# A change to a kernel

A Trainium2 kernel in raw Bass for eight cores. Each change is traced through the code before it is run; then its result is given, and at the end why.

## The inputs

From the reference program:

~~~python
D_MODEL = 1024
BATCH = 8
SEQ = 2048
DEPTH = 1
CHUNK = 64
N_MEM = 256
HEAD_DIM = 64
D_MIX = D_MODEL
FOX_HEADS = D_MIX // 2 // HEAD_DIM
CHK_HEADS = D_MIX // 2 // HEAD_DIM
D_FOX = FOX_HEADS * HEAD_DIM
D_CHK = CHK_HEADS * HEAD_DIM
LEFT_CHUNKS = 8
BAND = (LEFT_CHUNKS + 1) * CHUNK
MAX_REL = 128
N_REL = 2 * MAX_REL + 1
Q_BLOCK = 128
MEM_HEADS = 4
MEM_HEAD_DIM = D_MODEL // MEM_HEADS
D_FF = 4 * D_MODEL
EPS = 1e-6
D_IN = 3 * D_FOX + FOX_HEADS + 3 * D_CHK
def setup_inputs(seed: int = 0) -> dict:
    key = jax.random.key(seed)
    ks = jax.random.split(key, 24)
    f32 = jnp.float32
    def w(k, shape, fan_in):
        return jax.random.normal(k, shape, f32) * fan_in ** -0.5
    def gain(k, n):
        return 1.0 + 0.05 * jax.random.normal(k, (DEPTH, n), f32)
    return {
        'x': jax.random.normal(ks[0], (BATCH, SEQ, D_MODEL), f32),
        'mem': jax.random.normal(ks[1], (BATCH, N_MEM, D_MODEL), f32),
        'w_in': w(ks[2], (DEPTH, D_MODEL, D_IN), D_MODEL),
        'b_fgt': 3.0 + 0.1 * jax.random.normal(ks[3], (DEPTH, FOX_HEADS), f32),
        'rel_bias': 0.2 * jax.random.normal(ks[4], (DEPTH, CHK_HEADS, N_REL), f32),
        'g_fox_out': gain(ks[5], D_FOX),
        'g_chk_out': gain(ks[6], D_CHK),
        'w_out': w(ks[7], (DEPTH, D_MIX, D_MODEL), D_MIX),
        'g_mix_pre': gain(ks[8], D_MODEL),
        'g_mix_post': gain(ks[9], D_MODEL),
        'g_mem_kv': gain(ks[10], D_MODEL),
        'w_mq': w(ks[11], (DEPTH, D_MODEL, D_MODEL), D_MODEL),
        'w_mk': w(ks[12], (DEPTH, D_MODEL, D_MODEL), D_MODEL),
        'w_mv': w(ks[13], (DEPTH, D_MODEL, D_MODEL), D_MODEL),
        'w_mo': w(ks[14], (DEPTH, D_MODEL, D_MODEL), D_MODEL),
        'g_mem_pre': gain(ks[15], D_MODEL),
        'g_mem_post': gain(ks[16], D_MODEL),
        'w_ff1': w(ks[17], (DEPTH, D_MODEL, D_FF), D_MODEL),
        'w_ff2': w(ks[18], (DEPTH, D_FF, D_MODEL), D_FF),
        'g_ff_pre': gain(ks[19], D_MODEL),
        'g_ff_post': gain(ks[20], D_MODEL),
    }
~~~

## The kernel

This version passes the check below. Parts that the changes do not touch are left out, as marked.

~~~python
import numpy as np
from contextlib import ExitStack
import concourse.bass as bass
import concourse.mybir as mybir
from concourse.bass_utils import run_bass_kernel_spmd
F32 = mybir.dt.float32
BF16 = mybir.dt.bfloat16
AF = mybir.ActivationFunctionType
ALU = mybir.AluOpType
EPS = 1e-6
S_TOK = 2048
D = 1024
NSB = 4
D_IN = 3080
NW = 3
BANKS = {"first": {"L": (0, 1), "S": (2, 3, 4, 5)},
         "middle": {"L": (0, 1, 2, 3), "S": (4, 5), "F": (0, 1, 2, 3)},
         "last": {"L": (4, 5, 6, 7), "S": (4, 5), "F": (0, 1, 2, 3)}}
GROUPS = [("fq", 0), ("fk", 512), ("fv", 1024), ("cq", 1544), ("ck", 2056), ("cv", 2568)]
def host_consts():
    c = np.zeros((128, 896), np.float32)
    i = np.arange(128)
# ... lines 23 to 32 left out
def rel_layout(rel):
    p, q = np.arange(128)[:, None], np.arange(128)[None, :]
    idx = np.concatenate([128 - p + q, np.minimum(256 - p + q, 256)], axis=1)
    return np.ascontiguousarray(rel[:, idx].transpose(1, 0, 2))
def attn_items(I, kind):
    if kind == "fox":
        return [(e, j) for j in range(4 * I + 4) for e in range(2)]
    jl = list(range(max(0, 4 * I - 4), 4 * I + 4))
    first = max(4 * I - 1, 0)
    jl.remove(first)
    return [(e, j) for j in [first] + jl for e in range(2)]
def attn_cols(I, kind, j):
    if kind == "fox":
        return max(j - 4 * I, 0) * 128, 512
    lo, hi = max(j, 4 * I), min(j + 4, 4 * I + 3)
    return (lo - 4 * I) * 128, (hi - 4 * I + 1) * 128
def attn_masks(I, kind, j):
    if kind == "fox":
        r = j - 4 * I
        return [(r * 128, 128, "tri", 0)] if r >= 0 else []
    lo, hi = max(j, 4 * I), min(j + 4, 4 * I + 3)
    out = []
    near = [a for a in (j, j + 1) if lo <= a <= hi]
    if near:
        out.append(((near[0] - 4 * I) * 128, 128 * len(near), "E01", (near[0] - j) * 128))
    if lo <= j + 4 <= hi:
        out.append(((j + 4 - 4 * I) * 128, 128, "m4", 0))
    return out
def attention(J):
    flat = []
    for kind in ("fox", "chk"):
        for m in range(4):
            js = [j for e, j in attn_items(J, kind) if e == 0]
            flat += [(kind, m, j, j == js[-1]) for j in js]
    ahead = 2 if J == 0 else 1
    slots, later = [], []
    for i in range(len(flat) + ahead):
        units, hold, extra = [], 0, []
        before = flat[i - ahead] if i >= ahead else None
        cur = flat[i] if i < len(flat) else None
        if before:
            kind, m, j, last = before
            units += [("sb", J, kind, m, e, j) for e in range(2)]
            if last:
                if kind == "chk":
                    units += [u for us in later for u in us]
                    later = []
                units.append(("nm", J, kind, m))
                hold = 2 if J else 1
        if cur:
            units += [("sa", J, cur[0], cur[1], e, cur[2]) for e in range(2)]
        if before and before[3]:
            if kind == "fox":
                extra = [("pj", J, "cq", m)]
                if m == 3:
                    later = [[("sq", J, kind, 0), ("sq", J, kind, 1)], [("sq", J, kind, 2), ("sq", J, kind, 3)],
                             [("gf", J, kind)], [("gd", J, kind, 0), ("gd", J, kind, 1)], [("gd", J, kind, 2), ("gd", J, kind, 3)]]
            else:
                later.append([("sq", J, kind, m)])
        elif later:
            units += later.pop(0)
        slots.append((units, hold, extra))
    later += [[("gf", J, "chk")], [("gd", J, "chk", 0), ("gd", J, "chk", 1)], [("gd", J, "chk", 2), ("gd", J, "chk", 3)]]
    return slots, later
def site_beats(I, site, nxt, fill):
    def op(t, h):
        return ("op", I, site, t, h)
    ob = [("ob", I, site, t) for t in range(4)]
    xa = [("xa", nxt, I, t) for t in range(4)]
    xb = [("xb", nxt, I, t) for t in range(4)]
    tr = [("tr", nxt, I, t) for t in range(4)]
    beats = [[op(0, 0)], [op(0, 1)], [ob[0], op(1, 0)], [xa[0], op(1, 1)], [xb[0], ob[1], op(2, 0)], [tr[0], xa[1], op(2, 1)],
             [xb[1], ob[2], op(3, 0)], [tr[1], xa[2], op(3, 1)]]
    border = [[xb[2], ob[3]] + fill[0:1], [tr[2], xa[3]] + fill[1:2], [xb[3]] + fill[2:3], [tr[3]] + fill[3:4]]
    return [(0.6, b) for b in beats] + [(0.8 if fill else 1.4, b) for b in border]
def front_beats(I):
    J = I + 1
    beats = []
    fill = {name: [("pj", J, name, c) for c in range(4)] if J < NSB else [] for name in ("fv", "ck", "cv")}
    if I < 0:
        x1 = [[("xa", "mix", 1, c), ("xb", "mix", 1, c)] for c in range(4)]
        t1 = [[("tr", "mix", 1, c)] for c in range(4)]
        ck, cv = fill["ck"], fill["cv"]
        beats += [(1.0, x1[0] + [ck[0]]), (1.0, x1[1] + [ck[1]]), (1.3, t1[0] + [ck[2]]), (1.3, x1[2] + t1[1] + [ck[3]]),
                  (1.0, x1[3] + [cv[0]]), (1.3, t1[2] + [("e01",), cv[1]]), (1.3, t1[3] + [cv[2]]), (1.0, [cv[3]])]
        beats += [(0.3, [("fg", 1)])] + [(1.0, [("pj", 1, "fk", c)]) for c in range(2)] + [(0.2, [("cs", 1)])]
        beats += [(1.0, [("pj", 1, "fk", c)]) for c in range(2, 4)]
        beats += [(1.0, [("xa", "kv", 0, mt), ("xb", "kv", 0, mt), ("pj", 1, "fv", mt)]) for mt in range(2)]
        beats += [(1.0, [("pj", 1, "fv", 2), ("tr", "kv", 0, 0)]), (1.0, [("pj", 1, "fv", 3), ("tr", "kv", 0, 1)])]
        beats += [(0.5, [("kk", dc)]) for dc in range(8)]
        return beats
    beats += [(1.0, ([("fo", I - 1, 3)] if c == 0 and I else []) + [u]) for c, u in enumerate(fill["ck"])]
    beats += site_beats(I, "mix", "mem", fill["cv"])
    beats += [(1.0, [("q", I, dc)]) for dc in range(4)] + [(0.5, [("ms", I, 0)])]
    beats += [(1.0, [("q", I, dc)]) for dc in range(4, 6)] + [(0.5, [("ms", I, 1)])]
    beats += [(1.0, [("q", I, dc)]) for dc in range(6, 8)] + [(0.5, [("ms", I, 2)]), (0.8, [("mp", I, 0)]), (0.5, [("ms", I, 3)])]
    beats += [(0.8, [("mp", I, hd)]) for hd in range(1, 4)]
    return beats + site_beats(I, "mem", "ff", [])
def f1_beats(I):
    beats = []
    for f in range(32):
        units = []
        if I + 2 < NSB and f in (2, 6, 10, 14):
            units += [("xa", "mix", I + 2, f // 4), ("xb", "mix", I + 2, f // 4)]
        if I + 2 < NSB and f in (4, 8, 12, 16):
            units += [("tr", "mix", I + 2, f // 4 - 1)]
        beats.append((1.0, units + [("f1", I, f)]))
    return beats
def f2_beats(I):
    beats = []
    for half in range(2):
        for kg in range(4):
            for t in range(4):
                units = [("f2", I, half, kg, t)]
                if half == 1 and kg == 3 and t:
                    units.append(("fo", I, t - 1))
                beats.append((1.0, units))
    return beats
def merge(slots, beats):
    out = []
    rate = len(slots) / sum(w for w, _ in beats)
    due, hold, at = 1.0, 0, 0
    for w, units in beats:
        while due >= 1.0 and hold <= 0 and at < len(slots):
            own, hold, extra = slots[at]
            out += own + extra
            hold -= len(extra)
            at += 1
            due -= 1.0
        out += units
        hold -= 1
        due += rate * w
    for units, _, extra in slots[at:]:
        out += units + extra
    return out
def projections(J):
    fq, fk, fv = [[("pj", J, name, c) for c in range(4)] for name in ("fq", "fk", "fv")]
    if J == 1:
        vv = [("vv", mt, h) for h in range(2) for mt in range(2)]
        return [("phase", "middle")] + fq + [("bi", J)] + vv
    return ([("ones",)] if J == 2 else []) + [("fg", J), fq[0], fq[1], ("cs", J), fq[2], fq[3]] + fk[0:2] + [("bi", J)] + fk[2:4] + fv
def schedule():
    seq = []
    for t in range(4):
        seq += [("xa", "mix", 0, t), ("xb", "mix", 0, t), ("tr", "mix", 0, t)]
    later = []
    for J in range(NSB):
        pos = dict(zip((2, 6, 8, 10), later))
        for i, u in enumerate(projections(J)):
            seq += pos.pop(i, []) + [u]
        seq += [u for units in pos.values() for u in units]
        slots, later = attention(J)
        I = J - 1
        beats = front_beats(I)
        if I >= 0:
            beats = (f2_beats(I - 1) if I else []) + beats + f1_beats(I)
        seq += merge(slots, beats)
    I = NSB - 1
    rest = [(1.0, units) for units in later]
    for w, units in front_beats(I):
        rest.append((0.5 if units[-1][0] == "op" else 1.5 if w == 1.4 else 0.6, units))
    sums = [(units, 0, []) for _, units in f2_beats(I - 1)]
    seq += [("phase", "last")] + [u for units, _, _ in sums[:3] for u in units] + merge(sums[3:], rest) + [("fo", I - 1, 3)]
    for _, units in f1_beats(I) + f2_beats(I):
        seq += units
    return seq + [("fo", I, 3)]
def tables(seq):
    n, top = {}, {}
    bank, bank_before, used, last_done = {}, {}, [-1] * 8, [None] * 8
    phase = "first"
    sums = 0
    tmp, tmp_before, tmps = {}, {}, {}
    slabs, slab_at, slab_end = [], {}, {}
# ... lines 206 to 208 left out
    def signal(name, label):
        top[name] = top.get(name, 0) + 1
        n[name, label] = top[name]
        at[name, label] = here
    def sits(label, done, ring="L"):
        b = min(BANKS[phase][ring], key=lambda x: used[x])
        bank[label], bank_before[label] = b, last_done[b]
        used[b], last_done[b] = len(bank), done
    def holds(kind, size, label, done):
        r = tmps.setdefault(kind, [])
        tmp[label] = len(r) % size
        tmp_before[label] = r[len(r) - size] if len(r) >= size else None
        r.append(done)
    def slab(key, done):
        if key not in slabs:
            slabs.append(key)
        slab_end[key] = done
    for here, u in enumerate(seq):
        k = u[0]
        if k == "phase":
            phase = u[1]
            if phase == "last":
                last_done[6] = last_done[7] = ("dv_nr", (NSB - 1, "chk", 3))
        elif k == "xa":
            xn_no[u[1:]] = len(xn_no)
            signal("ac_xr", u[1:])
        elif k == "xb":
            signal("dv_xn", u[1:])
        elif k == "tr":
            signal("pe_tr", u[1:])
            signal("dv_tr", u[1:])
            sits(u, ("dv_tr", u[1:]))
        elif k in ("kk", "vv", "pj", "q"):
            signal("pe_pj", u)
            both = k in ("kk", "vv") or (k == "pj" and u[2] in ("fq", "fk", "fv"))
            ev[u] = "ac_ev" if both and len(ev) % 2 == 0 else "dv_ev"
            signal(ev[u], u)
            sits(u, (ev[u], u), "S" if sums else "L")
            if k != "pj" or u[2] != "cq" or u[1] == 0:
                key = {"kk": ("k", u[1] // 4), "vv": ("v", u[-1]), "pj": ("in", u[1], u[2] if k == "pj" else 0), "q": ("q", u[1], u[-1] // 4 if k == "q" else 0)}[k]
                slab(key, ("pe_pj", u))
        elif k == "fg":
            signal("pe_fg", u[1])
            signal("dv_fl", u[1])
            signal("ac_gl", u[1])
            signal("dv_fn", u[1])
            sits(u, ("dv_fl", u[1]))
        elif k == "cs":
            signal("pe_cs", u[1])
            signal("dv_cs", u[1])
            sits(u, ("dv_cs", u[1]))
        elif k == "bi":
            signal("dv_bi", u[1])
        elif k == "sa":
            signal("pe_s", u[1:])
            signal("ac_ex", u[1:])
            if attn_masks(u[1], u[2], u[5]):
                signal("dv_mk", u[1:])
            sits(u, ("ac_ex", u[1:]), "S")
            holds(*(("pt", 4) if u[1] else ("pt first", 8)), u[1:], ("pe_pv", u[1:]))
        elif k == "sb":
            signal("pe_pv", u[1:])
        elif k == "nm":
            signal("ac_nr", u[1:])
            signal("dv_nr", u[1:])
            holds("rd", 1, u, ("dv_nr", u[1:]))
        elif k == "sq":
            signal("ac_sq", u[1:])
        elif k == "gf":
            signal("pe_gf", u[1:])
            signal("ac_gr", u[1:])
            sits(u, ("ac_gr", u[1:]), "S")
            holds("lnv", 1, u, ("dv_gd", u[1:] + (3,)))
        elif k == "gd":
            signal("dv_gd", u[1:])
        elif k == "op":
            signal("pe_op", u[1:])
            signal("ac_ps", u[1:])
            signal("dv_pg", u[1:])
            sits(u, ("dv_pg", u[1:]))
            holds("op", 4, u, ("dv_po", u[1:4]))
            slab(("out" if u[2] == "mix" else "mo", u[1], u[4]), ("pe_op", u[1:]))
            if u[4] == 1:
                signal("dv_pa", u[1:4])
        elif k == "ob":
            signal("ac_pr", u[1:])
            signal("dv_po", u[1:])
        elif k == "ms":
            for mt in range(2):
                signal("pe_ms", u[1:] + (mt,))
                signal("ac_me", u[1:] + (mt,))
                sits(u + (mt,), ("ac_me", u[1:] + (mt,)))
        elif k == "mp":
            signal("pe_mn", u[1:])
            signal("ac_mr", u[1:])
            sits(u, ("ac_mr", u[1:]))
            holds("mrd", 2, u, ("dv_mo", u[1:] + (1,)))
            for c in range(2):
                signal("pe_mv", u[1:] + (c,))
                signal("dv_mo", u[1:] + (c,))
                sits(u + (c,), ("dv_mo", u[1:] + (c,)))
        elif k == "f1":
            signal("pe_f1", u[1:])
            signal("ac_rl", u[1:])
            signal("dv_f1", u[1:])
            sits(u, ("ac_rl", u[1:]))
            holds("ff", 2, u, ("dv_f1", u[1:]))
            slab(("f1", u[1], u[2] // 4), ("pe_f1", u[1:]))
        elif k == "f2":
            _, I, half, kg, t = u
            signal("pe_f2", u[1:])
# ... lines 320 to 323 left out
            if kg == 3:
                signal("ac_fs", (I, half, t))
                signal("dv_fg", (I, half, t))
                if half == 1:
                    holds("ff", 2, ("f2", I, half, t), ("dv_fo", (I, t)))
        elif k == "ones":
            signal("dv_ones", 1)
            signal("dv_ones", 2)
        elif k == "fo":
            signal("dv_fa", u[1:])
            signal("ac_fr", u[1:])
# ... lines 335 to 339 left out
    free = [(-1, b, None, 0) for b in range(NW)] + [(at[done], NW, done, 0), (at[done], NW + 1, done, 0), (at[normed], NW + 2, normed, 0)]
    free.append((at[seen], NW + 3, seen, 0))
    ones_after = seen
    for key in slabs:
# ... lines 344 to 346 left out
        slab_at[key] = (b, cnt + 1)
        loads.append((here, len(loads), key, end))
        free.append((at[slab_end[key]], b, slab_end[key], cnt + 1))
        if b == NW + 3:
            ones_after = slab_end[key]
    for J in range(1, NSB):
        for m in range(4):
            end = ("pe_pj", ("pj", J, "cq", m - 1) if m else ("pj", J - 1, "cq", 3))
            loads.append((at[end], len(loads), ("cq", J, m), end))
    loads = [x[2:] for x in sorted(loads)]
    return dict(n=n, names=sorted(top), bank=bank, bank_before=bank_before, tmp=tmp, tmp_before=tmp_before, loads=loads,
                slab_at=slab_at, ones_after=ones_after, xn_no=xn_no, ev=ev)
class Once:
    def __init__(self, eng):
        self.eng = eng
        self.seen = {}
    def wait_ge(self, sem, val):
        if self.seen.get(sem.name, 0) < val:
            self.seen[sem.name] = val
            self.eng.wait_ge(sem, val)
def build():
    nc = bass.Bass("TRN2", target_bir_lowering=False)
    SEQ = schedule()
    T = tables(SEQ)
    n, tmp_of, slab_at = T["n"], T["tmp"], T["slab_at"]
    def din(name, shape):
        return nc.dram_tensor(name, shape, F32, kind="ExternalInput").ap()
# ... lines 374 to 396 left out
    out_d = nc.dram_tensor("out", [S_TOK, D], F32, kind="ExternalOutput").ap()
    es = ExitStack()
    def sb(name, shape, dt):
        return es.enter_context(nc.sbuf_tensor(name, shape, dt))
# ... lines 401 to 410 left out
    GC = dict(mix=0, mem=8, ff=16, kv=24, fox=32, chk=36)
# ... lines 412 to 425 left out
    f32p = [sb(f"f32p{i}", [128, 512], F32) for i in range(2)]
    rd = sb("rd", [128, 512], F32)
    lnv = sb("lnv", [128, 512], F32)
    wcq = sb("wcq", [128, 8, 128], BF16)
# ... lines 430 to 438 left out
    bank = [es.enter_context(nc.psum_tensor(f"bank{i}", [128, 512], F32)) for i in range(8)]
    fv_slots = fv[:].rearrange("p a m e d -> p (a m e d)").rearrange("p (k n) -> p k n", n=512)
    def slots_of(I, slot, cnt):
        return (fv_slots if I == NSB - 1 else arena)[:, slot:slot + cnt, :].rearrange("p a b -> p (a b)")
    def mem_pt(I, hd, mt):
        return slots_of(I, 2 * hd + mt, 1)
    def mem_rd(u):
        return slots_of(u[1], 8 + 2 * tmp_of[u], 2).bitcast(F32)
    def op_tmp(u):
        return slots_of(u[1], 12 + 2 * tmp_of[u], 2).bitcast(F32)
    def xnp(site, I, t):
        no = T["xn_no"][site, I, t]
        return slots_of(0 if site == "mix" else I, (16 if no in (2, 3) else 20) + 2 * (no % 2), 2)
    def arena_f32(slot, cnt):
        return arena[:, slot:slot + cnt, :].rearrange("p a b -> p (a b)").bitcast(F32)
# ... lines 454 to 461 left out
    RT = xresf[:, 2048:4096].rearrange("p (h q) -> p h q", h=8)
# ... lines 463 to 471 left out
    s = {k: es.enter_context(nc.semaphore(k)) for k in T["names"]}
    ac_own = es.enter_context(nc.semaphore("ac_own"))
    dv_own = es.enter_context(nc.semaphore("dv_own"))
    d = {k: es.enter_context(nc.semaphore("d_" + k)) for k in
# ... lines 476 to 478 left out
    def bank_of(label):
        return bank[T["bank"][label]]
    def bcast_row(ap1d, cnt):
        return bass.AP(tensor=ap1d.tensor, offset=0, ap=[[0, 128], [1, cnt]])
    def wview(w):
        return w.rearrange("(kc p) n -> p kc n", p=128)
    w_in_v = wview(w_in_d)
    w2_v = wview(w_ff2_d)
    def slab_src(key):
        kind = key[0]
        if kind == "in":
            c0 = dict(GROUPS)[key[2]]
            return w_in_v[:, :, c0:c0 + 512]
        if kind == "f1":
            return wview(w_ff1_d)[:, :, key[2] * 512:(key[2] + 1) * 512]
        if kind == "f2":
            return w2_v[:, key[3] * 8:(key[3] + 1) * 8, key[2] * 512:(key[2] + 1) * 512]
        w = {"k": w_mk_d, "v": w_mv_d, "out": w_out_d, "q": w_mq_d, "mo": w_mo_d}[kind]
        return wview(w)[:, :, key[-1] * 512:(key[-1] + 1) * 512]
    def gain_row(I, site):
        i = ("mix", "mem", "ff").index(site)
        if I < NSB - 1:
            return gbc, d["gbc"], 16 * (3 * I + i + 1)
        return (gbc, d["gbc"], 16 * (3 * I + 1)) if site == "ff" else (gbc_last, d["gbc_last"], 16 * (i + 1))
    def xr(I, t):
        return (xres_last if I == NSB - 1 else xres)[:, t, :]
    def xs_no(J, t):
        return 4 * J - 4 + t
    def xs_ready(J, t):
        return (d[f"xs{t % 2}"], 16 * (xs_no(J, t) // 2 + 1)) if J else (d[f"xf{t}"], 16)
    def slab_buf(key):
        return wsl[slab_at[key][0]]
    def slab_sem(key):
        return d[f"w{slab_at[key][0]}"], 16 * slab_at[key][1]
    def k_ready(I, kind, m):
        name = "fk" if kind == "fox" else "ck"
        return ("pj", I, name, m)
    def gcol_load(eng, k, dram, cnt):
        src = bass.AP(tensor=dram.tensor, offset=0, ap=[[1, 128], [128, cnt]])
        eng.dma_start(out=gcol[:, GC[k]:GC[k] + cnt], in_=src, allow_slow_non_contiguous=True).then_inc(d["g_" + k], 16)
    def pe_program(eng):
        pe = Once(eng)
        def take_bank(label):
            before = T["bank_before"][label]
            if before is not None:
                pe.wait_ge(s[before[0]], n[before])
            return bank_of(label)
        def mm(out, pairs, first=True, last=True):
            inst = None
            for i, (l, r) in enumerate(pairs):
                inst = eng.matmul(out, lhsT=l, rhs=r, start=(first and i == 0), stop=(last and i == len(pairs) - 1))
            return inst
        def tr(u):
            _, site, I, t = u
            pe.wait_ge(s["dv_xn"], n["dv_xn", u[1:]])
            b = take_bank(u)[:].bitcast(BF16).rearrange("p (c q) -> p c q", c=8)
            xn = xnp(site, I, t)
            inst = None
            for c in range(8):
                inst = eng.transpose(b[:, c, :], xn[:, c * 128:(c + 1) * 128], ident_bf)
            inst.then_inc(s["pe_tr"], 1)
        def kk(u):
            dc = u[1]
            wt = slab_buf(("k", dc // 4))
            pe.wait_ge(*slab_sem(("k", dc // 4)))
            pe.wait_ge(s["dv_tr"], n["dv_tr", ("kv", 0, 1)])
            b = take_bank(u)
            mm(b[:, 0:256], [(wt[:, k, (dc % 4) * 128:(dc % 4) * 128 + 128], memT[:, k, 0:256]) for k in range(8)]).then_inc(s["pe_pj"], 1)
        def vv(u):
            _, mt, h = u
            wt = slab_buf(("v", h))
            pe.wait_ge(*slab_sem(("v", h)))
            b = take_bank(u)
            mm(b[:, :], [(memT[:, k, mt * 128:(mt + 1) * 128], wt[:, k, :]) for k in range(8)]).then_inc(s["pe_pj"], 1)
        def fg(u):
            I = u[1]
            pe.wait_ge(d["wfg"], 16)
            b = take_bank(u)
            inst = None
            for t in range(4):
                pe.wait_ge(s["dv_tr"], n["dv_tr", ("mix", I, t)])
                inst = mm(b[:, t * 8:(t + 1) * 8], [(hT[I][:, k, t * 128:(t + 1) * 128], wfg[:, k, :]) for k in range(8)])
            inst.then_inc(s["pe_fg"], 1)
        def cs(u):
            I = u[1]
            pe.wait_ge(d["cf"], 16)
            pe.wait_ge(s["dv_fn"], n["dv_fn", I])
            b = take_bank(u)
            inst = None
            for t in range(4):
                mm(b[:, 16 * t:16 * t + 8], [(tri_f, fl[:, t, :])])
                inst = mm(b[:, 16 * t + 8:16 * t + 16], [(ones_f, fl[:, t, :])])
            inst.then_inc(s["pe_cs"], 1)
        def pj(u):
            _, I, name, c = u
            if name == "cq" and I:
                pe.wait_ge(d["wcq"], 16 * (4 * I - 4 + c + 1))
                b = take_bank(u)
# ... lines 577 to 586 left out
            inst.then_inc(s["pe_pj"], 1)
        def sa(u):
            _, I, kind, m, e, j = u
            q = ("pj", I, "fq" if kind == "fox" else "cq", m)
            kr = k_ready(I, kind, m)
            pe.wait_ge(s_zero, 1)
# ... lines 593 to 603 left out
        def sb_(u):
            _, I, kind, m, e, j = u
            items = [it[1] for it in attn_items(I, kind) if it[0] == e]
            g = (I, kind, m)
            if g not in G_seen:
                G_seen.append(g)
                if len(G_seen) > 1:
                    pe.wait_ge(s["dv_nr"], n["dv_nr", G_seen[-2]])
            if attn_masks(I, kind, j):
                pe.wait_ge(s["dv_mk"], n["dv_mk", u[1:]])
            else:
                pe.wait_ge(s["ac_ex"], n["ac_ex", u[1:]])
            if j >= 4 * I:
                v = ("pj", I, "fv" if kind == "fox" else "cv", j - 4 * I)
                pe.wait_ge(s[T["ev"][v]], n[T["ev"][v], v])
            O = bank[6 + e]
# ... lines 620 to 623 left out
        def gf(u):
            _, I, kind = u
            pe.wait_ge(s["ac_sq"], n["ac_sq", (I, kind, 3)])
            b = take_bank(u)
            off = 0 if kind == "fox" else 4
            mm(b[:, :], [(ones_bf, yT[I][:, off + m, :]) for m in range(4)]).then_inc(s["pe_gf"], 1)
# ... lines 630 to 644 left out
        def q(u):
            _, I, dc = u
            wt = slab_buf(("q", I, dc // 4))
            pe.wait_ge(*slab_sem(("q", I, dc // 4)))
            pe.wait_ge(s["dv_tr"], n["dv_tr", ("mem", I, 3)])
            b = take_bank(u)
            mm(b[:, :], [(wt[:, k, (dc % 4) * 128:(dc % 4) * 128 + 128], h2T[I][:, k, :]) for k in range(8)]).then_inc(s["pe_pj"], 1)
        def ms(u):
            _, I, hd = u
            for c in range(2):
                for lab in (("q", I, 2 * hd + c), ("kk", 2 * hd + c)):
                    pe.wait_ge(s[T["ev"][lab]], n[T["ev"][lab], lab])
            for mt in range(2):
                b = take_bank(u + (mt,))
                mm(b[:, :], [(kmT[:, 2 * hd + c, mt * 128:(mt + 1) * 128], qT[I][:, 2 * hd + c, :]) for c in range(2)]).then_inc(s["pe_ms"], 1)
        def mp(u):
            _, I, hd = u
            P = [mem_pt(I, hd, mt) for mt in range(2)]
            pe.wait_ge(s["ac_me"], n["ac_me", (I, hd, 1)])
            b = take_bank(u)
            mm(b[:, :], [(ones_bf, P[mt]) for mt in range(2)]).then_inc(s["pe_mn"], 1)
            for lab in [("vv", mt, h) for mt in range(2) for h in range(2)]:
                pe.wait_ge(s[T["ev"][lab]], n[T["ev"][lab], lab])
            for c in range(2):
                b = take_bank(u + (c,))
                col = (2 * hd + c) * 128
                mm(b[:, :], [(vm[:, mt, col:col + 128], P[mt]) for mt in range(2)]).then_inc(s["pe_mv"], 1)
        def f1(u):
            _, I, f = u
            wt = slab_buf(("f1", I, f // 4))
            pe.wait_ge(*slab_sem(("f1", I, f // 4)))
            pe.wait_ge(s["dv_tr"], n["dv_tr", ("ff", I, 3)])
            b = take_bank(u)
            cc = f % 4
            mm(b[:, :], [(wt[:, k, cc * 128:(cc + 1) * 128], h3T[I][:, k, :]) for k in range(8)]).then_inc(s["pe_f1"], 1)
        def f2(u):
            _, I, half, kg, t = u
            pe.wait_ge(*slab_sem(("f2", I, half, kg)))
            pe.wait_ge(s["dv_f1"], n["dv_f1", (I, kg * 8 + 7)])
            lab = ("f2", I, half, t)
            b = take_bank(lab) if kg == 0 else bank_of(lab)
            wt = slab_buf(("f2", I, half, kg))
            mm(b[:, :], [(arena[:, kg * 8 + i, t * 128:(t + 1) * 128], wt[:, i, :]) for i in range(8)],
               first=(kg == 0), last=(kg == 3)).then_inc(s["pe_f2"], 1)
        pe.wait_ge(d["cbf"], 16)
        parts = dict(tr=tr, kk=kk, vv=vv, fg=fg, cs=cs, pj=pj, sa=sa, sb=sb_, gf=gf, op=op, q=q, ms=ms, mp=mp, f1=f1, f2=f2)
        for u in SEQ:
            if u[0] in parts:
                parts[u[0]](u)
    def act_program(eng):
        act = Once(eng)
        own = [0]
        stats = [0]
        def chain(inst):
            inst.then_inc(ac_own, 1)
            own[0] += 1
        def settle():
            act.wait_ge(ac_own, own[0])
        def xa(u):
            _, site, I, t = u
            no = T["xn_no"][u[1:]]
            src = norm_src(site, I, t)
            if site == "mix":
                act.wait_ge(*xs_ready(I, t))
            elif site == "kv":
                act.wait_ge(d[f"mem{t}"], 16)
            else:
# ... lines 712 to 720 left out
            eng.activation(out=r, in_=l, func=AF.Exp, scale=-0.5).then_inc(s["ac_xr"], 1)
        def e01(u):
            act.wait_ge(s_setup, 1)
            eng.activation(out=E01[:, :, :], in_=RT, func=AF.Exp).then_inc(s_setup_a, 1)
        def evac(u):
            if T["ev"][u] != "ac_ev":
                return
            act.wait_ge(s["pe_pj"], n["pe_pj", u])
            b = bank_of(u)
            if u[0] == "kk":
                eng.copy(out=kmT[:, u[1], :], in_=b[:, 0:256]).then_inc(s["ac_ev"], 1)
            elif u[0] == "vv":
                eng.copy(out=vm[:, u[1], u[2] * 512:(u[2] + 1) * 512], in_=b[:, :]).then_inc(s["ac_ev"], 1)
            elif u[0] == "q":
                eng.mul(out=qT[u[1]][:, u[2], :], in_=b[:, :], mul=1.0 / 16).then_inc(s["ac_ev"], 1)
            else:
                _, I, name, c = u
                if name in ("fq", "cq"):
                    act.wait_ge(s_zero, 1)
                    eng.mul(out=qz[0:64, 2 * c, :], in_=b[0:64, :], mul=0.125)
                    eng.mul(out=qz[64:128, 2 * c + 1, :], in_=b[64:128, :], mul=0.125).then_inc(s["ac_ev"], 1)
                elif name in ("fv", "cv"):
                    src = b[:, :].rearrange("p (m e d) -> p m e d", m=4, e=2, d=64)
                    dst = fv[:, 4 * I + c, :, 0:3:2, :] if name == "fv" else cv[:, (4 * I + c) % 8, :, 0:3:2, :]
                    act.wait_ge(s["dv_ones"], n["dv_ones", 2 if name == "fv" and I >= 2 else 1])
                    eng.copy(out=dst, in_=src).then_inc(s["ac_ev"], 1)
                else:
                    dst = fkT[:, c, I * 512:(I + 1) * 512] if name == "fk" else ckT[:, c, (I % 2) * 512:(I % 2) * 512 + 512]
                    eng.copy(out=dst, in_=b[:, :]).then_inc(s["ac_ev"], 1)
        def fg(u):
            I = u[1]
            act.wait_ge(s["dv_fl"], n["dv_fl", I])
            chain(eng.activation(out=fl[:], in_=fl[:], func=AF.Exp, scale=-1.0))
            settle()
            eng.activation(out=fl[:], in_=fl[:], func=AF.Ln, bias=1.0, scale=1.0).then_inc(s["ac_gl"], 1)
        def sa(u):
            _, I, kind, m, e, j = u
            h = 2 * m + e
# ... lines 759 to 767 left out
            eng.activation(out=pt_of(u)[:, n0:n1], in_=bank_of(u)[:, n0:n1], func=AF.Exp, bias=bias,
                           scale=1.0).then_inc(s["ac_ex"], 1)
        def nm(u):
            g = u[1:]
            take_tmp(act, u)
            act.wait_ge(s["pe_pv"], n["pe_pv", g + attn_items(g[0], g[1])[-1]])
            eng.activation(out=rd[0:64, :], in_=bank[6][64:128, :], func=AF.Ln)
            chain(eng.activation(out=rd[64:128, :], in_=bank[7][0:64, :], func=AF.Ln))
            settle()
            eng.activation(out=rd[:, :], in_=rd[:, :], func=AF.Exp, scale=-1.0).then_inc(s["ac_nr"], 1)
        def sq(u):
            g = u[1:]
            I, kind, m = g
            act.wait_ge(s["dv_nr"], n["dv_nr", g])
            act.wait_ge(s["pe_pj"], max(n["pe_pj", ("pj", I, name, 3)] for name in ("ck", "cv", "cq")))
            off = 0 if kind == "fox" else 4
            eng.activation(out=yT[I][:, off + m, :], in_=y32[:, m, :], func=AF.Square).then_inc(s["ac_sq"], 1)
        def gf(u):
            take_tmp(act, u)
            act.wait_ge(s["pe_gf"], n["pe_gf", u[1:]])
            chain(eng.activation(out=lnv[:], in_=bank_of(u)[:, :], func=AF.Ln, bias=EPS, scale=1.0 / 512))
            settle()
            eng.activation(out=lnv[:], in_=lnv[:], func=AF.Exp, scale=-0.5).then_inc(s["ac_gr"], 1)
        def op(u):
            _, I, site, t, h = u
            act.wait_ge(s["pe_op"], n["pe_op", u[1:]])
            junk_free()
            eng.activation(out=junk[:], in_=bank_of(u)[:, :], func=AF.Square, accum_out=post_col(site, t, h)).then_inc(s["ac_ps"], 1)
            junk_by[:] = ["ac_ps", n["ac_ps", u[1:]]]
        junk_by = []
        def junk_free():
            if junk_by:
                act.wait_ge(s[junk_by[0]], junk_by[1])
        def ob(u):
            _, I, site, t = u
            act.wait_ge(s["dv_pa"], n["dv_pa", u[1:]])
            chain(eng.activation(out=post_col(site, t, 3), in_=post_col(site, t, 2), func=AF.Ln, bias=EPS, scale=1.0 / D))
            settle()
            eng.activation(out=post_col(site, t, 4), in_=post_col(site, t, 3), func=AF.Exp, scale=-0.5).then_inc(s["ac_pr"], 1)
        def ms(u):
            _, I, hd = u
            for mt in range(2):
                act.wait_ge(s["pe_ms"], n["pe_ms", u[1:] + (mt,)])
                eng.activation(out=mem_pt(I, hd, mt), in_=bank_of(u + (mt,))[:, :], func=AF.Exp).then_inc(s["ac_me"], 1)
        def mp(u):
            take_tmp(act, u)
            mrd = mem_rd(u)
            act.wait_ge(s["pe_mn"], n["pe_mn", u[1:]])
            chain(eng.activation(out=mrd, in_=bank_of(u)[:, :], func=AF.Ln))
            settle()
            eng.activation(out=mrd, in_=mrd, func=AF.Exp, scale=-1.0).then_inc(s["ac_mr"], 1)
        def f1(u):
            rl = f32p[take_tmp(act, u)]
            act.wait_ge(s["pe_f1"], n["pe_f1", u[1:]])
            eng.activation(out=rl[:], in_=bank_of(u)[:, :], func=AF.Relu).then_inc(s["ac_rl"], 1)
        def f2(u):
            _, I, half, kg, t = u
            if kg < 3:
                return
            act.wait_ge(s["pe_f2"], n["pe_f2", u[1:]])
            junk_free()
            eng.activation(out=junk[:], in_=bank_of(("f2", I, half, t))[:, :], func=AF.Square,
                           accum_out=post_col("ff", t, half)).then_inc(s["ac_fs"], 1)
            junk_by[:] = ["ac_fs", n["ac_fs", (I, half, t)]]
        def fo(u):
            _, I, t = u
            act.wait_ge(s["dv_fa"], n["dv_fa", u[1:]])
            chain(eng.activation(out=post_col("ff", t, 3), in_=post_col("ff", t, 2), func=AF.Ln, bias=EPS, scale=1.0 / D))
            settle()
            eng.activation(out=post_col("ff", t, 4), in_=post_col("ff", t, 3), func=AF.Exp, scale=-0.5).then_inc(s["ac_fr"], 1)
# ... lines 838 to 840 left out
        eng.dma_start(out=cf32[:], in_=consts_d[:, 0:256]).then_inc(d["cf"], 16)
        parts = dict(xa=xa, e01=e01, kk=evac, vv=evac, pj=evac, q=evac, fg=fg, sa=sa, nm=nm, sq=sq, gf=gf, op=op, ob=ob, ms=ms, mp=mp,
                     f1=f1, f2=f2, fo=fo)
        for u in SEQ:
            if u[0] in parts:
                parts[u[0]](u)
    def post_col(site, t, i):
        c = 24 + 20 * ("mix", "mem", "ff").index(site) + 5 * t + i
        return stat[:, c:c + 1]
    def xn_col(no, i):
        c = 3 * (no % 8) + i
        return stat[:, c:c + 1]
    def pt_of(u):
        return (ptile if u[1] else pt_first)[tmp_of[u[1:]]]
    def norm_src(site, I, t):
        if site == "mix":
            return xstage[t % 2] if I else xfirst[t]
        return xres[:, t, :] if site == "kv" else xr(I, t)
    def take_tmp(eng, label):
        before = T["tmp_before"][label]
        if before is not None:
            eng.wait_ge(s[before[0]], n[before])
        return tmp_of[label]
    def dve_program(eng):
        dve = Once(eng)
        own = [0]
        def chain(inst):
            inst.then_inc(dv_own, 1)
            own[0] += 1
        def settle():
            dve.wait_ge(dv_own, own[0])
        def xb(u):
            _, site, I, t = u
            no = T["xn_no"][u[1:]]
            dve.wait_ge(s["ac_xr"], n["ac_xr", u[1:]])
            eng.tensor_scalar(out=xnp(site, I, t), in0=norm_src(site, I, t), scalar1=xn_col(no, 2), scalar2=None,
                              op0=ALU.mult).then_inc(s["dv_xn"], 1)
        def tr(u):
            _, site, I, t = u
            g0 = GC[site]
            gb = gcol[:, g0:g0 + 8].unsqueeze(2).to_broadcast([128, 8, 128])
            dst = memT if site == "kv" else dstT[site][I]
            dve.wait_ge(d["g_" + site], 16)
            dve.wait_ge(s["pe_tr"], n["pe_tr", u[1:]])
            b = bank_of(u)[:].bitcast(BF16).rearrange("p (c q) -> p c q", c=8)
            eng.tensor_tensor(out=dst[:, :, t * 128:(t + 1) * 128], in0=b, in1=gb, op=ALU.mult).then_inc(s["dv_tr"], 1)
        def e01(u):
            dve.wait_ge(d["cch"], 16)
            dve.wait_ge(d["RT"], 16)
            eng.tensor_tensor(out=RT, in0=RT, in1=cch[:, :].unsqueeze(2).to_broadcast([128, 8, 256]), op=ALU.subtract).then_inc(s_setup, 1)
            dve.wait_ge(d["cbf"], 16)
            dve.wait_ge(s_setup_a, 1)
            eng.tensor_tensor(out=E01[:, :, 0:128], in0=E01[:, :, 0:128], in1=m0_bf.unsqueeze(1).to_broadcast([128, 8, 128]),
                              op=ALU.mult).then_inc(s_setup, 1)
        def ones(u):
            end = T["ones_after"]
            dve.wait_ge(s[end[0]], n[end])
            eng.memset(fv[:, 8:16, :, 1, :], 1.0).then_inc(s["dv_ones"], 1)
        def evac(u):
            if T["ev"][u] != "dv_ev":
                return
            dve.wait_ge(s["pe_pj"], n["pe_pj", u])
            b = bank_of(u)
            if u[0] == "kk":
                eng.tensor_copy(out=kmT[:, u[1], :], in_=b[:, 0:256]).then_inc(s["dv_ev"], 1)
            elif u[0] == "vv":
                eng.tensor_copy(out=vm[:, u[1], u[2] * 512:(u[2] + 1) * 512], in_=b[:, :]).then_inc(s["dv_ev"], 1)
            elif u[0] == "q":
                eng.tensor_scalar(out=qT[u[1]][:, u[2], :], in0=b[:, :], scalar1=1.0 / 16, scalar2=None, op0=ALU.mult).then_inc(s["dv_ev"], 1)
            else:
                _, I, name, c = u
                if name in ("fq", "cq"):
                    dve.wait_ge(s_zero, 1)
                    eng.tensor_scalar(out=qz[0:64, 2 * c, :], in0=b[0:64, :], scalar1=0.125, scalar2=None, op0=ALU.mult)
                    eng.tensor_scalar(out=qz[64:128, 2 * c + 1, :], in0=b[64:128, :], scalar1=0.125, scalar2=None,
                                      op0=ALU.mult).then_inc(s["dv_ev"], 1)
                elif name in ("fv", "cv"):
                    src = b[:, :].rearrange("p (m e d) -> p m e d", m=4, e=2, d=64)
                    dst = fv[:, 4 * I + c, :, 0:3:2, :] if name == "fv" else cv[:, (4 * I + c) % 8, :, 0:3:2, :]
                    dve.wait_ge(s["dv_ones"], n["dv_ones", 2 if name == "fv" and I >= 2 else 1])
                    eng.tensor_copy(out=dst, in_=src).then_inc(s["dv_ev"], 1)
                else:
                    dst = fkT[:, c, I * 512:(I + 1) * 512] if name == "fk" else ckT[:, c, (I % 2) * 512:(I % 2) * 512 + 512]
                    eng.tensor_copy(out=dst, in_=b[:, :]).then_inc(s["dv_ev"], 1)
        def fg(u):
            I = u[1]
            dve.wait_ge(d["bf"], 16)
            dve.wait_ge(s["pe_fg"], n["pe_fg", I])
            if I:
                dve.wait_ge(s["pe_cs"], n["pe_cs", I - 1])
            eng.tensor_tensor(out=fl[:], in0=bank_of(u)[:, 0:32].rearrange("p (t h) -> p t h", t=4),
                              in1=bfbc[:, :].unsqueeze(1).to_broadcast([128, 4, 8]), op=ALU.add).then_inc(s["dv_fl"], 1)
            dve.wait_ge(s["ac_gl"], n["ac_gl", I])
            eng.tensor_scalar(out=fl[:], in0=fl[:], scalar1=-1.0, scalar2=None, op0=ALU.mult).then_inc(s["dv_fn"], 1)
        def cs(u):
            I = u[1]
            b = bank_of(u)
            dve.wait_ge(s["pe_cs"], n["pe_cs", I])
            settle()
            for t in range(4):
                TT = 4 * I + t
                o = 16 * t
                inst = eng.tensor_tensor(out=c_all[:, TT, :], in0=b[:, o:o + 8], in1=carry[:, TT, :], op=ALU.add)
                chain(eng.tensor_tensor(out=carry[:, TT + 1, :], in0=b[:, o + 8:o + 16], in1=carry[:, TT, :], op=ALU.add)) if t < 3 else \
                    eng.tensor_tensor(out=carry[:, TT + 1, :], in0=b[:, o + 8:o + 16], in1=carry[:, TT, :], op=ALU.add).then_inc(s["dv_cs"], 1)
                if t < 3:
                    settle()
        def bi(u):
            I = u[1]
            nj = 4 * I + 4
            dve.wait_ge(s["dv_cs"], n["dv_cs", I])
            if I:
                dve.wait_ge(s["ac_ex"], n["ac_ex", (I - 1, "fox", 3) + attn_items(I - 1, "fox")[-1]])
            eng.tensor_tensor(out=biasI[:, 0:nj, :], in0=carry[:, nj - 2, :].unsqueeze(1).to_broadcast([128, nj, 8]),
                              in1=c_all[:, 0:nj, :], op=ALU.subtract).then_inc(s["dv_bi"], 1)
        def sa(u):
            _, I, kind, m, e, j = u
            masks = attn_masks(I, kind, j)
            if not masks:
                return
            P = pt_of(u)
            dve.wait_ge(d["cbf"], 16)
            if kind == "chk":
                dve.wait_ge(s_setup, 2)
            dve.wait_ge(s["ac_ex"], n["ac_ex", u[1:]])
            inst = None
            for c0, w, which, mc in masks:
                mk = E01[:, 2 * m + e, mc:mc + w] if which == "E01" else mask_bf[which]
                inst = eng.tensor_tensor(out=P[:, c0:c0 + w], in0=P[:, c0:c0 + w], in1=mk, op=ALU.mult)
            inst.then_inc(s["dv_mk"], 1)
        def nm(u):
            g = u[1:]
            I, kind, m = g
            if kind == "chk":
                dve.wait_ge(s["dv_gd"], n["dv_gd", (I, "fox", m)])
            elif I:
                dve.wait_ge(s["dv_gd"], n["dv_gd", (I - 1, "chk", m)])
            dve.wait_ge(s["ac_nr"], n["ac_nr", g])
            eng.tensor_tensor(out=y32[0:64, m, :], in0=bank[6][0:64, :], in1=rd[0:64, :], op=ALU.mult)
            eng.tensor_tensor(out=y32[64:128, m, :], in0=bank[7][64:128, :], in1=rd[64:128, :], op=ALU.mult).then_inc(s["dv_nr"], 1)
        def gd(u):
            _, I, kind, m = u
            g0, off = GC[kind], 0 if kind == "fox" else 4
            dve.wait_ge(d["g_" + kind], 16)
            dve.wait_ge(s["ac_gr"], n["ac_gr", (I, kind)])
            dve.wait_ge(s["dv_nr"], n["dv_nr", (I, kind, m)])
            eng.scalar_tensor_tensor(out=yT[I][:, off + m, :], in0=y32[:, m, :], scalar=gcol[:, g0 + m:g0 + m + 1],
                                     in1=lnv[:], op0=ALU.mult, op1=ALU.mult).then_inc(s["dv_gd"], 1)
        def op(u):
            _, I, site, t, h = u
            row, loaded, cnt = gain_row(I, site)
            dve.wait_ge(loaded, cnt)
            take_tmp(dve, u)
            tmp = op_tmp(u)
            dve.wait_ge(s["ac_ps"], n["ac_ps", u[1:]])
            eng.tensor_tensor(out=tmp, in0=bank_of(u)[:, :], in1=row[:, h * 512:(h + 1) * 512], op=ALU.mult).then_inc(s["dv_pg"], 1)
            if h == 1:
                eng.tensor_tensor(out=post_col(site, t, 2), in0=post_col(site, t, 0), in1=post_col(site, t, 1),
                                  op=ALU.add).then_inc(s["dv_pa"], 1)
        def ob(u):
            _, I, site, t = u
            if site == "mix":
                dve.wait_ge(d[f"xr{t}"], 16 * (I + 1))
            dve.wait_ge(s["dv_pg"], n["dv_pg", u[1:] + (1,)])
            dve.wait_ge(s["ac_pr"], n["ac_pr", u[1:]])
            inst = None
            for h in range(2):
                xs = xr(I, t)[:, h * 512:(h + 1) * 512]
                inst = eng.scalar_tensor_tensor(out=xs, in0=op_tmp(("op", I, site, t, h)), scalar=post_col(site, t, 4), in1=xs,
                                                op0=ALU.mult, op1=ALU.add)
            inst.then_inc(s["dv_po"], 1)
        def mp(u):
            _, I, hd = u
            mrd = mem_rd(u)
            dve.wait_ge(s["ac_mr"], n["ac_mr", u[1:]])
            for c in range(2):
                dve.wait_ge(s["pe_mv"], n["pe_mv", u[1:] + (c,)])
                eng.tensor_tensor(out=oT[I][:, 2 * hd + c, :], in0=bank_of(u + (c,))[:, :], in1=mrd, op=ALU.mult).then_inc(s["dv_mo"], 1)
        def f1(u):
            _, I, f = u
            rl = f32p[tmp_of[u]]
            dve.wait_ge(s["ac_rl"], n["ac_rl", u[1:]])
            eng.tensor_tensor(out=arena[:, f, :], in0=rl[:], in1=rl[:], op=ALU.mult).then_inc(s["dv_f1"], 1)
        def f2(u):
            _, I, half, kg, t = u
            if kg < 3:
                return
            dst = half0[I][:, t, :] if half == 0 else f32p[take_tmp(dve, ("f2", I, half, t))][:]
            row, loaded, cnt = gain_row(I, "ff")
            dve.wait_ge(loaded, cnt)
            dve.wait_ge(s["ac_fs"], n["ac_fs", (I, half, t)])
            eng.tensor_tensor(out=dst, in0=bank_of(("f2", I, half, t))[:, :], in1=row[:, half * 512:(half + 1) * 512],
                              op=ALU.mult).then_inc(s["dv_fg"], 1)
        def fo(u):
            _, I, t = u
            eng.tensor_tensor(out=post_col("ff", t, 2), in0=post_col("ff", t, 0), in1=post_col("ff", t, 1), op=ALU.add).then_inc(s["dv_fa"], 1)
            dve.wait_ge(s["dv_fg"], n["dv_fg", (I, 1, t)])
            dve.wait_ge(s["ac_fr"], n["ac_fr", (I, t)])
            inst = None
            for h in range(2):
                src = half0[I][:, t, :] if h == 0 else f32p[tmp_of[("f2", I, 1, t)]][:]
                xs = xr(I, t)[:, h * 512:(h + 1) * 512]
                inst = eng.scalar_tensor_tensor(out=xs, in0=src, scalar=post_col("ff", t, 4), in1=xs, op0=ALU.mult, op1=ALU.add)
            inst.then_inc(s["dv_fo"], 1)
        eng.memset(fv[:, 0:8, :, 1, :], 1.0)
        eng.memset(cv[:, :, :, 1, :], 1.0).then_inc(s["dv_ones"], 1)
        eng.memset(qz[0:64, 1:8:2, :].bitcast(F32), 0.0)
        eng.memset(qz[64:128, 0:8:2, :].bitcast(F32), 0.0).then_inc(s_zero, 1)
        chain(eng.memset(carry[:, 0, :], 0.0))
        parts = dict(ones=ones, xb=xb, tr=tr, e01=e01, kk=evac, vv=evac, pj=evac, q=evac, fg=fg, cs=cs, bi=bi, sa=sa, nm=nm, gd=gd, op=op, ob=ob, mp=mp,
                     f1=f1, f2=f2, fo=fo)
        for u in SEQ:
            if u[0] in parts:
                parts[u[0]](u)
    def pool_program(eng):
        pool = Once(eng)
        eng.dma_start(out=wfg[:], in_=w_in_v[:, :, 1536:1544]).then_inc(d["wfg"], 16)
        for key, end in T["loads"]:
            if end is not None:
                pool.wait_ge(s[end[0]], n[end])
            if key[0] == "cq":
                eng.dma_start(out=wcq[:], in_=w_in_v[:, :, 1544 + key[2] * 128:1544 + key[2] * 128 + 128]).then_inc(d["wcq"], 16)
            else:
                eng.dma_start(out=slab_buf(key), in_=slab_src(key)).then_inc(slab_sem(key)[0], 16)
    def sp_program(eng):
        sp = Once(eng)
        def load_xs(J, t):
            no = xs_no(J, t)
            if no >= 2:
                sp.wait_ge(s["dv_xn"], n["dv_xn", ("mix", 1 + (no - 2) // 4, (no - 2) % 4)])
            rows = slice((4 * J + t) * 128, (4 * J + t + 1) * 128)
            eng.dma_start(out=xstage[no % 2], in_=x_d[rows, :]).then_inc(d[f"xs{no % 2}"], 16)
        def load_xr(I, t):
            eng.dma_start(out=xr(I, t), in_=x_d[(4 * I + t) * 128:(4 * I + t + 1) * 128, :]).then_inc(d[f"xr{t}"], 16)
        def load_gbc(k, dram):
            eng.dma_start(out=gbc[:], in_=bcast_row(dram, D)).then_inc(d["gbc"], 16)
        for t in range(4):
            eng.dma_start(out=xfirst[t], in_=x_d[t * 128:(t + 1) * 128, :]).then_inc(d[f"xf{t}"], 16)
        sp.wait_ge(*slab_sem(("in", 0, "fk")))
        for t in range(2):
            load_xs(1, t)
        eng.dma_start(out=cch[:], in_=bass.AP(tensor=rel_d.tensor, offset=256, ap=[[0, 128], [257, 8]]),
                      allow_slow_non_contiguous=True).then_inc(d["cch"], 16)
        sp.wait_ge(*slab_sem(("in", 0, "fv")))
        eng.dma_start(out=RT, in_=relt_d).then_inc(d["RT"], 16)
        gcol_load(eng, "fox", g_fox_d, 4)
        gcol_load(eng, "chk", g_chk_d, 4)
        gcol_load(eng, "kv", g_mem_kv_d, 8)
        for t in range(2, 4):
            load_xs(1, t)
        for mt in range(2):
            eng.dma_start(out=xres[:, mt, :], in_=mem_d[mt * 128:(mt + 1) * 128, :]).then_inc(d[f"mem{mt}"], 16)
        gcol_load(eng, "mem", g_mem_pre_d, 8)
# ... lines 1094 to 1136 left out
    s_setup = es.enter_context(nc.semaphore("dv_setup"))
    s_setup_a = es.enter_context(nc.semaphore("ac_setup"))
    s_zero = es.enter_context(nc.semaphore("dv_zero"))
# ... lines 1140 to 1147 left out
_NC_CACHE = {}
def kernel(**inputs):
# ... lines 1150 to 1152 left out
    B = x.shape[0]
# ... lines 1154 to 1161 left out
    shared["consts"] = host_consts()
    if "nc" not in _NC_CACHE:
        _NC_CACHE["nc"] = build()
    nc = _NC_CACHE["nc"]
    in_maps = []
    for b in range(B):
        m = dict(shared)
        m["x"] = x[b]
        m["mem"] = mem[b]
        in_maps.append(m)
    res = run_bass_kernel_spmd(nc, in_maps, core_ids=list(range(B)))
    return np.stack([r["out"] for r in res.results], axis=0).astype(np.float32)
~~~

## The check

Each version is built for the chip and then run in the instruction-level simulator with its race detector on. The run must end, and the outputs must be finite and agree with the reference within bounds. A version can fail by a data race, a semaphore race, a deadlock, NaN or inf, wrong values, a read of memory that it has not written, or a refusal by the build. The simulator fills memory that was never written with NaN and refuses most reads of bytes that still belong to an earlier tile.

## Change 1, to the kernel above

~~~diff
--- before.py
+++ after.py
@@ -78,12 +78,13 @@
                     units += [u for us in later for u in us]
                     later = []
                 units.append(("nm", J, kind, m))
+                extra = [("ny", J, kind, m)]
                 hold = 2 if J else 1
         if cur:
             units += [("sa", J, cur[0], cur[1], e, cur[2]) for e in range(2)]
         if before and before[3]:
             if kind == "fox":
-                extra = [("pj", J, "cq", m)]
+                extra.append(("pj", J, "cq", m))
                 if m == 3:
                     later = [[("sq", J, kind, 0), ("sq", J, kind, 1)], [("sq", J, kind, 2), ("sq", J, kind, 3)],
                              [("gf", J, kind)], [("gd", J, kind, 0), ("gd", J, kind, 1)], [("gd", J, kind, 2), ("gd", J, kind, 3)]]
@@ -149,17 +150,21 @@
                 beats.append((1.0, units))
     return beats
 def merge(slots, beats):
-    out = []
+    out, more = [], []
     rate = len(slots) / sum(w for w, _ in beats)
     due, hold, at = 1.0, 0, 0
     for w, units in beats:
+        out += [u for u in units if u[0] == "xb"]
+        units = [u for u in units if u[0] != "xb"]
         while due >= 1.0 and hold <= 0 and at < len(slots):
             own, hold, extra = slots[at]
-            out += own + extra
-            hold -= len(extra)
+            out += own + [u for u in extra if u[0] == "pj"]
+            more += [u for u in extra if u[0] == "ny"]
+            hold -= len(extra) - len(more)
             at += 1
             due -= 1.0
-        out += units
+        out += units + more
+        more = []
         hold -= 1
         due += rate * w
     for units, _, extra in slots[at:]:
@@ -270,8 +275,9 @@
             signal("pe_pv", u[1:])
         elif k == "nm":
             signal("ac_nr", u[1:])
+            holds("rd", 1, u, ("dv_nr", u[1:]))
+        elif k == "ny":
             signal("dv_nr", u[1:])
-            holds("rd", 1, u, ("dv_nr", u[1:]))
         elif k == "sq":
             signal("ac_sq", u[1:])
         elif k == "gf":
@@ -968,7 +974,7 @@
                 mk = E01[:, 2 * m + e, mc:mc + w] if which == "E01" else mask_bf[which]
                 inst = eng.tensor_tensor(out=P[:, c0:c0 + w], in0=P[:, c0:c0 + w], in1=mk, op=ALU.mult)
             inst.then_inc(s["dv_mk"], 1)
-        def nm(u):
+        def ny(u):
             g = u[1:]
             I, kind, m = g
             if kind == "chk":
@@ -1047,7 +1053,7 @@
         eng.memset(qz[0:64, 1:8:2, :].bitcast(F32), 0.0)
         eng.memset(qz[64:128, 0:8:2, :].bitcast(F32), 0.0).then_inc(s_zero, 1)
         chain(eng.memset(carry[:, 0, :], 0.0))
-        parts = dict(ones=ones, xb=xb, tr=tr, e01=e01, kk=evac, vv=evac, pj=evac, q=evac, fg=fg, cs=cs, bi=bi, sa=sa, nm=nm, gd=gd, op=op, ob=ob, mp=mp,
+        parts = dict(ones=ones, xb=xb, tr=tr, e01=e01, kk=evac, vv=evac, pj=evac, q=evac, fg=fg, cs=cs, bi=bi, sa=sa, ny=ny, gd=gd, op=op, ob=ob, mp=mp,
                      f1=f1, f2=f2, fo=fo)
         for u in SEQ:
             if u[0] in parts:
~~~

### Trace

1. The diff, hunk by hunk.
 - `attention`: every `nm` slot gets `extra = [("ny", J, kind, m)]`, and fox slots append the `cq` projection to it.
 - `merge`: `xb` units go ahead of the beat's slots. `ny` units collect in `more` and are emitted after the beat's units. `hold` is reduced by `len(extra) - len(more)`.
 - `tables`: `nm` signals `ac_nr` and holds `rd`; `ny` signals `dv_nr`.
 - The DVE handler `nm` becomes `ny`, touching `y32`, `rd` and banks 6 and 7. Its `parts` entry follows.

2. Names. ACT keeps `nm`, which fills `rd` and increments `ac_nr`. DVE `ny` waits `s["ac_nr"]`, and `n["dv_nr", g]` is filled at `ny` with the same label shape `u[1:]` = (J, kind, m). Labels are looked up after the whole sequence is numbered, so no key is missing. `rd` has one slot, and its done label is still ("dv_nr", g). Operands and memories of the two multiplies are unchanged, so legality holds.

3. `xb` ahead of slots: can DVE stand at `xb` while ACT needs later DVE work before it reaches `xa`? For J = 0 the sum of the `front_beats(-1)` weights is 9.2 + 0.3 + 2 + 0.2 + 2 + 2 + 2 + 4 = 21.7. There are 4·4 fox + 4·4 chk = 32 items plus `ahead` 2, so 34 slots and `rate` = 1.567.
 - Beat 0: `xb(mix,1,0)`, slot 0, `xa`. ACT runs slot 0's two exps, needing only PE and the earlier `bi`, then `xa`. This closes.
 - Beat 3: `xb(mix,1,2)`, then slots 4 and 5. Their `sb` units use items 2 and 3, whose masks stood in slots 2 and 3, ahead of this `xb` on DVE. The `pt first` slots reused belong to items 0 and 1. ACT reaches `xa`, so this closes too.
 - Beat 4: `xb(mix,1,3)` then slots 6 and 7, using the masks of slots 4 and 5; same result.

4. Is an `xn` buffer overwritten early by the hoist? Mix tile (1,2) has number 6, slot 20, shared with number 4, which is (1,0). Its `tr` stands in beat 2, and DVE's `tr` waits `pe_tr` before DVE arrives at `xb` in beat 3. Number 7 shares with number 5, whose `tr` stands in beat 3, before beat 4. The order is kept by that `pe_tr` wait.

5. The moved `ny`: who waits for `dv_nr`? PE's `sb_`: for a new group, `pe.wait_ge(s["dv_nr"], n["dv_nr", G_seen[-2]])`. So a slot holding the next group's first `sb` must not need anything that keeps DVE from reaching `ny`. Question: can `merge` emit such a slot between the `nm` slot and the end of that beat?
 - For J ≥ 1, `hold` = 2. A fox slot gives 2 − (2 − 1) = 1 and a chk slot 2 − (1 − 1) = 2. Both are positive, so the `while` stops and `ny` follows in the same beat.
 - For J = 0, `hold` = 1. A chk slot gives 1 − 0 = 1, which stops. A fox slot gives 1 − (2 − 1) = 0, so the loop goes on if `due >= 1.0`.

6. Run `due` through the beats of J = 0. Fox `nm` slots are i = 5, 9, 13, 17, since items 3, 7, 11, 15 are last and `ahead` is 2.
 - Beat 0: 1.0, slot 0, 0; then +1.567.
 - Beat 1: slot 1, leaving 0.567; then 2.134.
 - Beat 2 (1.3): slots 2 and 3, leaving 0.134; then 2.171.
 - Beat 3 (1.3): slots 4 and 5, leaving 0.171. Slot 5 is an `nm` slot, but `due` stops the loop; `ny` for m = 0 ends the beat. Then 2.207.
 - Beat 4 (1.0): slots 6 and 7, leaving 0.207; then 1.774.
 - Beat 5 (1.3): slot 8, leaving 0.774; then 2.811.
 - Beat 6 (1.3): slot 9 is the `nm` slot of m = 1. `hold` becomes 0 and `due` 1.811, so slot 10 is emitted in the same beat. Its empty `extra` with `len(more)` = 1 lifts `hold` to 1 and stops the loop.

7. Beat 6 in sequence: slot 9 (`sb` of item 7, `nm(0,fox,1)`, `sa` of item 9), `pj cq 1`, slot 10 (`sb` of item 8, `sa` of item 10), `tr(mix,1,3)`, `pj cv 2`, and only then `ny(0,fox,1)`.
 - Item 8 is (fox, m = 2, j = 0), the first of its group. `G_seen[-2]` is (0, fox, 1), so PE waits for `dv_nr` ≥ 2.
 - `dv_nr` is 1 after the `ny` of m = 0. The second increment comes only from `ny(0,fox,1)` on DVE.

8. Can DVE get to that `ny`? Before it on DVE stand the mask multiplies of item 10, two of them. Item 10 is m = 2, j = 2, and `attn_masks(0, "fox", 2)` has r = 2 ≥ 0, so a mask exists. DVE waits `s["ac_ex"]` for item 10. ACT's exp for item 10 needs the scores that PE makes in `sa`, which lies behind `sb` of item 8 in PE's program. Some `sa` lines are left out on both engines, but the exp reads `bank_of(u)`, so it needs `pe_s` for valid scores, and its increment comes from this instruction alone. The Trainium skill's architecture overview gives each engine its own instruction stream, synchronised only through semaphores. Its TensorE page has matmuls start and complete in program order; the only pull-ahead it describes is of weight loads, so `sa` does not overtake the blocked wait.

9. The cycle: PE `sb(item 8)` → `dv_nr` from DVE `ny(0,fox,1)` → DVE mask of item 10 → ACT exp of item 10 → PE `sa(item 10)` → behind PE `sb(item 8)`. No other writer increments `dv_nr`, since the `nm` handler left DVE's `parts`. Before the change DVE did the multiply at slot 9 itself, ahead of slot 10's masks, so the same two-slot beat was harmless. The order is fixed in `SEQ`, so no timing avoids it.

10. Remaining places. `y32` readers `sq` and `gd` wait `dv_nr`, so they cannot read early. The `bank[6]`/`bank[7]` overwrite is guarded by the very wait that blocks. The "last" phase label `("dv_nr", (NSB - 1, "chk", 3))` still exists. The chk slots of J = 0 stop the loop at once. None of these is met before beat 6.

11. Weighing. The hoisted `xb` units stay ordered up to beat 6, and no earlier unordered access was found in the printed lines. The wait cycle of steps 7 to 9 is certain on every schedule and falls within the first attention block. The forecast is a hang, with PE, ACT and DVE waiting on each other.

Verdict before the run: it deadlocks (chance of passing: 3 in 100).

### Result

The version deadlocked.

~~~text
DeadlockException: Deadlock detected!
simulate(): machine quiescent with 5 timeline(s) still parked — deadlock:
  Core 0: DVE waits for ACT, ACT waits for PE, PE waits for DVE.
  Core 0: DVE is stuck at I-10567 (EventSemaphore, just before kernel.py:975): ac_ex (Sem101) is 20 and must be >= 21. ACT I-7361 (Activation, kernel.py:774) would add 1, but comes 1 instruction after I-7360, where ACT is stuck; 523 more instructions would add to it.
  Core 0: ACT is stuck at I-7360 (EventSemaphore, just before kernel.py:774): pe_s (Sem144) is 20 and must be >= 21. PE I-422 (Matmult, kernel.py:535) would add 1, but comes 6 instructions after I-416, where PE is stuck; 523 more instructions would add to it.
  Core 0: PE is stuck at I-416 (EventSemaphore, just before kernel.py:535): dv_nr (Sem126) is 1 and must be >= 2. DVE I-10577 (TensorTensor, kernel.py:986) would add 1, but comes 10 instructions after I-10567, where DVE is stuck; 30 more instructions would add to it.
  Core 0: SP is stuck at I-13010 (EventSemaphore, just before kernel.py:1080): dv_xn (Sem132) is 8 and must be >= 9. DVE I-10650 (TensorScalarPtr, kernel.py:882) would add 1, but comes 83 instructions after I-10567, where DVE is stuck; 41 more instructions would add to it.
  Core 0: PL is stuck at I-12751 (EventSemaphore, just before kernel.py:1070): pe_pj (Sem142) is 20 and must be >= 22. PE I-443 (Matmult, kernel.py:535) would add 1, but comes 27 instructions after I-416, where PE is stuck; 119 more instructions would add to it.
~~~

## Trying a fix

Steps 6 to 9 found it: `dv_nr` at 1 needing 2 is `ny(0,fox,1)`, behind DVE's wait for `ac_ex` 21. `merge` must stop while `more` is filled. The hoist hides the same slip at J = 2, f1 beat 14; each same-beat `xa` must precede its `xb`.

~~~diff
--- before.py
+++ after.py
@@ -155,7 +155,8 @@
     due, hold, at = 1.0, 0, 0
     for w, units in beats:
-        out += [u for u in units if u[0] == "xb"]
-        units = [u for u in units if u[0] != "xb"]
-        while due >= 1.0 and hold <= 0 and at < len(slots):
+        early = [u for u in units if u[0] == "xb" or (u[0] == "xa" and ("xb",) + u[1:] in units)]
+        out += early
+        units = [u for u in units if u not in early]
+        while due >= 1.0 and hold <= 0 and not more and at < len(slots):
             own, hold, extra = slots[at]
             out += own + [u for u in extra if u[0] == "pj"]
~~~

`not more` keeps slot 10 behind `ny(0,fox,1)`. At J = 2, f1 beat 14 emits slots 65 and 66; item 65 has mask `m4`, so `xb(mix,3,3)` ahead of its `xa` would close another cycle. Hoisting both removes it. The new risk is ACT waiting earlier for mem or for staged x, the latter partly through left-out SP lines; neither should need that beat's attention slots. A pass is likely. Chance of passing: 87 in 100.

The patched version passed the check.

The pass confirms that the two changed places together suffice in the simulator; the patched version was not run on a chip. It cures the fault: `ny` still follows its beat's units and `xb` still leads them. What it gives up is the place of slot 10 in beat 6, of slot 14 in beat 8 and of slot 18 in beat 11, each behind a fox `nm` slot of J = 0, and, for a same-beat pair, ACT's `xa` after that beat's exps. No run tested the `early` lines alone. The forecast's view of the left-out SP lines was a guess.

## Why change 1 failed

The rule comes from the code: a unit that satisfies a wait must precede, in its engine's order, anything that depends on the waiting engine's later work. Before the change the DVE multiply stood inside the `nm` slot, so no count in `merge` could put a later mask ahead of it. The same rule covers a hoisted `xb`: its `xa` must not stand behind ACT work that needs DVE work behind that `xb`.

A chip would hang too: the Trainium skill's architecture page has engine streams synchronise only through semaphores, and TensorE matmuls run in program order.

The trace in hindsight. The verdict was right. Step 10's "None of these is met before beat 6" does not hold for the overwrite of banks 6 and 7. Slot 6 in beat 4 opens pair 1 on them behind the same wait, with `dv_nr` ≥ 1, which the `ny` that ends beat 3 satisfies.

Steps 5 to 9 decided it. Step 8 inferred ACT's `pe_s` wait from a left-out line; the message confirms it.

Step 3 ran only beats 0, 3 and 4 of the `xb` hoist. The `xb` units of beat 1, of the `kv` beats, of `site_beats` and of `f1_beats` were not traced. A count for J = 2 shows the gap: 81 slots over weights of 99.6 give a rate of 0.813. Slot 64 goes out at f = 12 with `hold` 2, f = 13 emits no slot, and f = 14 has `due` 2.36 and emits slots 65 and 66 between the hoisted `xb(mix,3,3)` and its `xa`. No run reached that ring. The patched version moves such an `xa` ahead together with its `xb`.

To carry over. When a change defers a unit that satisfies another engine's wait, or hoists one that waits, run the merge counter by hand for each slot kind and each J. For a deferred unit, check that its engine has nothing ahead of it that needs work another engine does behind its wait for that unit. For a hoisted wait, check that nothing its engine does behind the wait is needed before the awaited unit can run.
